# A change to a kernel

A Trainium2 kernel in Tile for eight cores. Each change is traced through the code before it is run; then its result is given, and at the end why.

## The inputs

From the reference program:

~~~python
D_MODEL = 1024
BATCH = 1
SEQ = 256
DEPTH = 1
D_MIX = D_MODEL
ATTN_WIDTH = D_MIX // 2
CONV_WIDTH = D_MIX - ATTN_WIDTH
N_HEADS = 8
HEAD_DIM = ATTN_WIDTH // N_HEADS
CONV_KERNEL = 31
MOBA_BLOCK = 256
MOBA_TOPK = 3
Q_CHUNK = 64
ROPE_THETA = 10000.0
D_FF = -(-8 * D_MODEL // (3 * 256)) * 256
EPS = 1e-6
D_IN = 3 * ATTN_WIDTH + 2 * CONV_WIDTH
kernel_name = "hymba_conformer_moba_swiglu"
_drawn_inputs = setup_float32
def setup_float32(seed: int = 0) -> dict:
    key = jax.random.key(0)
    ks = jax.random.split(key, 16)
    f32 = jnp.float32
    L = DEPTH
    def nrm(k, shape, scale):
        return jax.random.normal(k, shape, f32) * scale
    return {
        "x": jax.random.normal(ks[0], (BATCH, SEQ, D_MODEL), f32),
        "norm1_g": 1.0 + nrm(ks[1], (L, D_MODEL), 0.02),
        "w_in": nrm(ks[2], (L, D_MODEL, D_IN), D_MODEL ** -0.5),
        "glu_b": nrm(ks[3], (L, 2 * CONV_WIDTH), 0.02),
        "q_norm_g": 1.0 + nrm(ks[4], (L, HEAD_DIM), 0.02),
        "k_norm_g": 1.0 + nrm(ks[5], (L, HEAD_DIM), 0.02),
        "dw_w": nrm(ks[6], (L, CONV_KERNEL, CONV_WIDTH), CONV_KERNEL ** -0.5),
        "dw_b": nrm(ks[7], (L, CONV_WIDTH), 0.02),
        "conv_ln_g": 1.0 + nrm(ks[8], (L, CONV_WIDTH), 0.02),
        "conv_ln_b": nrm(ks[9], (L, CONV_WIDTH), 0.02),
        "w_out": nrm(ks[10], (L, D_MIX, D_MODEL), D_MIX ** -0.5),
        "norm2_g": 1.0 + nrm(ks[11], (L, D_MODEL), 0.02),
        "w_gate": nrm(ks[12], (L, D_MODEL, D_FF), D_MODEL ** -0.5),
        "w_up": nrm(ks[13], (L, D_MODEL, D_FF), D_MODEL ** -0.5),
        "w_down": nrm(ks[14], (L, D_FF, D_MODEL), D_FF ** -0.5),
    }
def setup_float32(seed=0):
    import zlib
    import numpy as np
    out = dict(_drawn_inputs(seed))
    spreads = {}
    factors = {'norm1_g': 4.977,
     'glu_b': 6.43,
     'q_norm_g': 8.0,
     'k_norm_g': 8.0,
     'dw_b': 9.299,
     'conv_ln_g': 19.186,
     'conv_ln_b': 19.161,
     'norm2_g': 4.096}
    for name, (base, spread) in spreads.items():
        noise = np.random.default_rng([zlib.crc32(name.encode()), seed]).standard_normal(out[name].shape)
        drawn = base * np.exp(spread * noise) if base else spread * noise
        out[name] = __import__('jax').numpy.asarray(drawn.astype(out[name].dtype))
    for name, factor in factors.items():
        out[name] = (out[name] * factor).astype(out[name].dtype)
    return out
def setup_inputs():
    return {k: jnp.asarray(v).astype(jnp.bfloat16) for k, v in setup_float32(0).items()}
~~~

## The kernel

This version passes the check below.

~~~python
import numpy as np
from concourse import mybir
import concourse.bass as bass
F32 = mybir.dt.float32
BF = mybir.dt.bfloat16
ALU = mybir.AluOpType
ACTF = mybir.ActivationFunctionType
AX = mybir.AxisListType
G = [list(range(8))]
ALLAX = ("core_a", "core_b", "hbm")
def input_shard_spec():
    return {
        "w_out": (None, None, ALLAX),
        "w_gate": (None, None, ALLAX),
        "w_up": (None, None, ALLAX),
        "w_down": (None, None, ALLAX),
        "dw_w": (None, None, ALLAX),
        "dw_b": (None, ALLAX),
        "conv_ln_g": (None, ALLAX),
        "conv_ln_b": (None, ALLAX),
        "norm2_g": (None, ALLAX),
    }
def _consts():
    pos = np.arange(256, dtype=np.float32)
    inv = (10000.0 ** (-np.arange(0, 64, 2, dtype=np.float32) / 64)).astype(np.float32)
    ang = pos[:, None] * inv[None, :]
    cos, sin = np.cos(ang), np.sin(ang)
    tab = np.stack([cos, -sin, sin], 1).reshape(2, 128, 3, 32).transpose(1, 0, 2, 3)
    return tab.reshape(128, 192)
def kernel(tc, ins, outs):
    nc = tc.nc
    cs_d = nc.inline_tensor(_consts(), name="c_cs")
    x = ins["x"][0]
    out = outs[0][0]
    w_in = ins["w_in"][0]
    sync = mybir.DependencyInfo(mybir.DependencyClass.Sync, mybir.DependencyReason.DATA)
    def after(later, earlier):
        tc.add_manual_dep(later.ins, earlier.ins.name, sync, reason="load placement")
    with tc.sbuf_pool(name="sb", bufs=1) as sb, tc.psum_pool(name="ps", bufs=1) as ps, \
            nc.allow_non_contiguous_dma(reason="column slices"):
        T = lambda shape, dt, name: sb.tile(shape, dt, name=name)
        def P(shape, dt, name, tag):
            return ps.tile(shape, dt, name=name, tag=tag, bufs=4 if tag == "mm" else 2)
        stg = [T([128, 9, 2], F32, f"stg{t}") for t in range(2)]
        SP = ((0, 64), (64, 64), (128, 128))
        mix = [T([128, 8, n], BF, f"mix{q}") for q, (_, n) in enumerate(SP)]
        h2 = [T([128, 8, 128], BF, f"h2_{t}") for t in range(2)]
        s2g = [T([128, 8, 1], F32, f"s2g{t}") for t in range(2)]
        ag = [[T([128, w, 128], BF, f"ag{t}{f}") for f, w in enumerate((8, 8, 6))] for t in range(2)]
        y = [T([128, 8, 128], BF, f"y{t}") for t in range(2)]
        shared = stg + s2g + mix + h2 + ag[0] + ag[1] + y
        xh = [T([128, 2, 512], BF, f"xh{c}") for c in range(2)]
        g1n = T([8, 128], BF, "g1n")
        win = [T([128, 8, 64], BF, f"win{b}") for b in range(5)]
        cs = T([128, 192], F32, "cs")
        gqk = T([128, 2, 64], BF, "gqk")
        dwn = T([31, 64], BF, "dwn")
        glun = T([2, 64], BF, "glun")
        dwbn = T([1, 64], BF, "dwbn")
        lnn = T([2, 64], BF, "lnn")
        g2n = T([1, 128], BF, "g2n")
        x_own = T([128, 2, 128], BF, "x_own")
        wout = T([128, 8, 128], BF, "wout")
        wg = T([128, 8, 352], BF, "wg")
        wu = T([128, 8, 352], BF, "wu")
        wd = T([128, 22, 128], BF, "wd")
        xr = x.rearrange("(t p) f -> p t f", p=128)
        wv = w_in.rearrange("(k p) (b f) -> p k b f", p=128, f=512)
        with tc.manual_schedule(), \
                tc.collective(replica_groups=G, shared_outs=[t[:] for t in shared], sems=15) as cc:
            *sem_st, sem_y0, sem_ya, sem_y1 = cc.sems
            sem_st, sem_q = sem_st[0:2], sem_st[2:]
            sem_m, sem_h, sem_s, sem_f = sem_q[0:3], sem_q[3:5], sem_q[5:3:-1], sem_q[6:10]
            def loads(items):
                done, todo, group = {}, [], []
                for k, (eng, tile, o, i) in enumerate(items):
                    if not isinstance(eng, tuple):
                        if group:
                            done[(s, 16 * len(group))] = group
                        s, group = tc.alloc_semaphore(f"ld_{tile.name}"), []
                    group.append(tile[:])
                    todo.append((eng[0] if isinstance(eng, tuple) else eng, o, i, s))
                done[(s, 16 * len(group))] = group
                with tc.tile_critical(done=done):
                    for eng, o, i, s in todo:
                        eng.dma_start(out=o, in_=i).then_inc(s, 16)
            def gather(dst, src, sem, pattern="R p f -> S p R f", **sizes):
                inc = cc.remote_dma_broadcast_einops(dst, src, remote_sem=sem, repeat=pattern, strict_dest=False,
                                                      sizes=sizes or None)
                cc.wait_inc(sem, inc, acquire=[dst])
            dum = T([128, 512], BF, "dum")
            nc.vector.memset(dum[:], 0.0)
            junk = T([1, 4], F32, "junk")
            nc.scalar.preload_act_table(ACTF.Exp)
            nc.scalar.dma_start(out=g1n[:], in_=ins["norm1_g"][0].rearrange("(k f) -> k f", f=128))
            for c in range(2):
                nc.sync.dma_start(out=xh[c][:], in_=xr[:, :, c * 512:(c + 1) * 512])
            nc.sync.dma_start(out=dwn[:], in_=ins["dw_w"][0])
            apid = nc.scalar.partition_id()
            for b in (4, 3):
                nc.scalar.dma_start(out=win[b][:], in_=wv[:, :, b, bass.ds(apid * 64, 64)])
            spid = nc.sync.partition_id()
            glu2 = ins["glu_b"][0].rearrange("(u f) -> u f", u=2)[:, bass.ds(spid * 64, 64)]
            wl = [(nc.sync, win[b], win[b][:], wv[:, :, b, bass.ds(spid * 64, 64)]) for b in range(3)]
            nc.sync.dma_start(out=glun[:], in_=glu2)
            nc.sync.dma_start(out=win[1][:], in_=wv[:, :, 1, bass.ds(spid * 64, 64)])
            loads(wl[0:1] + [((nc.sync,), dwbn, dwbn[:], ins["dw_b"][:, :])] + wl[2:3])
            nc.sync.dma_start(out=g2n[:], in_=ins["norm2_g"][:, :])
            for i, n in enumerate(("conv_ln_g", "conv_ln_b")):
                nc.sync.dma_start(out=lnn[i:i + 1, :], in_=ins[n][:, :])
            onesf = T([128, 128], F32, "ones")
            nc.gpsimd.memset(onesf[:], 1.0)
            ident = T([128, 128], BF, "ident")
            nc.gpsimd.affine_select(out=ident[:], in_=onesf[:], pattern=[[-1, 128]], compare_op=ALU.is_equal,
                                    fill=0.0, base=0, channel_multiplier=1)
            nc.gpsimd.dma_start(out=cs[:], in_=cs_d[:, :])
            for i, n in enumerate(("q_norm_g", "k_norm_g")):
                nc.gpsimd.dma_start(out=gqk[:, i, :], in_=ins[n][0].partition_broadcast(128))
            mask = T([128, 256], BF, "mask")
            nc.vector.memset(mask[:], 0.0)
            nc.gpsimd.affine_select(out=mask[:, 128:256], in_=mask[:, 0:128], pattern=[[-1, 128]],
                                    compare_op=ALU.is_ge, fill=-1e30, base=0, channel_multiplier=1)
            hsh = T([128, 288], BF, "hsh")
            nc.vector.memset(hsh[:, 0:30], 0.0)
            nc.vector.memset(hsh[:, 285:288], 0.0)
            for t in range(2):
                nc.vector.memset(stg[t][:, 8, 0:1], 0.0)
                nc.vector.memset(stg[t][:, 8, 1:2], 1e-6 / (2 ** 18 if t else 1))
            mhalf = T([128, 4], F32, "mhalf")
            nc.vector.memset(mhalf[:], -0.5)
            onecb = T([128, 1], BF, "onecb")
            nc.vector.memset(onecb[:], 1.0)
            onesr = T([1, 128], BF, "onesr")
            nc.vector.memset(onesr[:], 1.0)
            identf = T([128, 128], F32, "identf")
            nc.vector.tensor_copy(identf[:], ident[:])
            ident2 = T([128, 64], BF, "ident2")
            for h in range(2):
                hs = slice(64 * h, 64 * h + 64)
                nc.vector.tensor_copy(ident2[hs, :], ident[hs, hs])
            eps8 = T([128, 8], F32, "eps8")
            nc.vector.memset(eps8[:], 1e-6 / 8)
            warm = [0]
            def dummies(n, wp=None, tag="sm"):
                if wp is None:
                    warm[0] += 1
                    wp = P([128, 512], F32, f"warm{warm[0]}", tag)[:]
                for _ in range(n):
                    nc.tensor.matmul(wp, lhsT=dum[:, 0:128], rhs=dum[:, 0:wp.shape[-1]], start=True, stop=True)
            nc.sync.dma_start(out=x_own[:], in_=xr[:, :, bass.ds(spid * 128, 128)])
            wov = ins["w_out"][0].rearrange("(s r p) f -> s p r f", s=2, p=64)
            for s in range(2):
                nc.sync.dma_start(out=wout[64 * s:64 * s + 64], in_=wov[s])
            wgv = ins["w_gate"][0].rearrange("(k p) f -> p k f", p=128)
            wuv = ins["w_up"][0].rearrange("(k p) f -> p k f", p=128)
            nc.sync.dma_start(out=wg[:, 0:2], in_=wgv[:, 0:2])
            w0 = P([128, 512], F32, "w0", "mm")[:]
            dummies(5, w0)
            ssx = T([128, 2, 2], F32, "ssx")
            sqj = T([128, 2, 512], BF, "sqj")
            sqk = T([128, 2, 512], BF, "sqk")
            def squares(c):
                nc.scalar.activation(out=sqj[:, c], in_=xh[c][:, 0, :], func=ACTF.Square, scale=1.0 / 32,
                                     accum_out=ssx[:, 0, c:c + 1])
                nc.vector.scalar_tensor_tensor(out=sqk[:, c], in0=xh[c][:, 1, :], scalar=1.0 / 1024, in1=xh[c][:, 1, :],
                                               op0=ALU.mult, op1=ALU.mult, accum_out=ssx[:, 1, c:c + 1])
            g1p = P([128, 8], BF, "g1p", "sm")
            nc.tensor.transpose(g1p[:], g1n[:], ident[0:8, 0:8])
            sc1 = T([128, 8], F32, "sc1")
            xgT = T([128, 8, 256], BF, "xgT")
            xts = {}
            def xT(k):
                xts[k] = P([128, 2, 128], BF, f"xt{k}", {2: "sm", 3: "mm", 4: "mm", 5: "mm", 7: "sm"}.get(k, "xt"))[:]
                for t in range(2):
                    nc.tensor.transpose(xts[k][:, t, :], xh[k // 4][:, t, (k % 4) * 128:(k % 4) * 128 + 128], ident[:])
            def xev(k, eng):
                src = xts[k].rearrange("p t f -> p (t f)")
                if eng == "v":
                    nc.vector.tensor_scalar(out=xgT[:, k, :], in0=src, scalar1=sc1[:, k:k + 1], scalar2=None,
                                            op0=ALU.mult)
                else:
                    nc.scalar.activation(out=xgT[:, k, :], in_=src, func=ACTF.Copy, scale=sc1[:, k:k + 1])
            v1t = P([128, 16], F32, "v1t", "sm")
            v1p = v1t[:]
            squares(0)
            nc.vector.tensor_copy(sc1[:], g1p[:])
            xT(0)
            dummies(1, w0)
            for h in range(2):
                hs = slice(64 * h, 64 * h + 64)
                nc.tensor.matmul(v1t[hs, :], lhsT=dwn[:], rhs=ident[0:31, h:h + 31:2], start=True, stop=True)
            xT(1)
            xT(2)
            squares(1)
            xev(0, "v")
            sc2 = T([128, 16], F32, "sc2")
            nc.vector.tensor_scalar(out=sc2[:], in0=v1p, scalar1=0.5, scalar2=None, op0=ALU.mult)
            msx = T([128, 2], F32, "msx")
            nc.vector.scalar_tensor_tensor(out=msx[:], in0=ssx[:, :, 0], scalar=1e-6, in1=ssx[:, :, 1], op0=ALU.add,
                                           op1=ALU.add)
            rsx = T([128, 2], F32, "rsx")
            nc.gpsimd.tensor_tensor(out=rsx[:], in0=msx[:], in1=mhalf[:, 0:2], op=ALU.pow)
            dg = T([128, 16, 64], BF, "dg")
            def taps(eng, j0, j1):
                sh = [128, j1 - j0, 64]
                eng.tensor_tensor(out=dg[:, j0:j1], in0=ident2[:].unsqueeze(1).to_broadcast(sh),
                                  in1=sc2[:, j0:j1].unsqueeze(2).to_broadcast(sh), op=ALU.mult)
            xT(3)
            xev(1, "v")
            xT(4)
            xT(5)
            xev(2, "s")
            xev(3, "s")
            taps(nc.gpsimd, 5, 16)
            xT(6)
            xT(7)
            xev(4, "v")
            xev(5, "s")
            xev(6, "v")
            xev(7, "s")
            taps(nc.vector, 0, 5)
            rbp = P([128, 128], F32, "rbp", "sm")
            rbc = T([128, 128], F32, "rbc")
            ga = {u: P([128, 128], F32, f"ga{u}", "mm")[:] for u in (4, 3)}
            def glu(u, k):
                for t in range(2):
                    nc.tensor.matmul(ga[u][64 * t:64 * t + 64, :], lhsT=win[u][:, k, :],
                                     rhs=xgT[:, k, t * 128:(t + 1) * 128], start=(k == 0), stop=(k == 7))
            for k in range(5):
                glu(4, k)
            for t in range(2):
                nc.tensor.matmul(rbp[64 * t:64 * t + 64, :], lhsT=rsx[:, t:t + 1].to_broadcast([128, 64]),
                                 rhs=identf[:], start=True, stop=True)
            glu(4, 5)
            glu(4, 6)
            glu(4, 7)
            v1q = P([128, 2], F32, "v1q", "sm")
            for h in range(2):
                nc.tensor.matmul(v1q[64 * h:64 * h + 64, :], lhsT=glun[:], rhs=ident[0:2, 0:2], start=True, stop=True)
            for k in range(8):
                glu(3, k)
            nc.vector.tensor_copy(rbc[:], rbp[:])
            hgg, glb = (T([128, 1], F32, n) for n in ("hgg", "glb"))
            nc.scalar.mul(hgg[:], v1q[:, 1:2], 0.5)
            nc.scalar.copy(glb[:], v1q[:, 0:1])
            gsv = T([128, 128], F32, "gsv")
            nc.vector.tensor_tensor(out=gsv[:], in0=ga[4], in1=rbc[:], op=ALU.mult)
            th = T([128, 128], F32, "th")
            nc.scalar.activation(out=th[:], in_=gsv[:], func=ACTF.Tanh, scale=0.5, bias=hgg[:])
            asv = T([128, 128], F32, "asv")
            nc.vector.tensor_tensor(out=asv[:], in0=ga[3], in1=rbc[:], op=ALU.mult)
            th1 = T([128, 128], F32, "th1")
            nc.vector.tensor_scalar(out=th1[:], in0=th[:], scalar1=1.0, scalar2=None, op0=ALU.add)
            for t, o in ((0, 30), (1, 157)):
                hs = slice(64 * t, 64 * t + 64)
                nc.vector.scalar_tensor_tensor(out=hsh[hs, o:o + 128], in0=asv[hs], scalar=glb[hs], in1=th1[hs],
                                               op0=ALU.add, op1=ALU.mult)
            nc.vector.tensor_copy(hsh[64:128, 29:157], hsh[0:64, 30:158])
            nc.vector.tensor_copy(hsh[0:64, 158:286], hsh[64:128, 157:285])
            At = T([128, 2, 4, 32], F32, "At")
            Bt = T([128, 2, 2, 2, 32], F32, "Bt")
            tabs = cs[:, 0:192].rearrange("p (t c d) -> p t c d", t=2, c=3)
            g4 = gqk.rearrange("p i (s d) -> p (i s) d", s=2)
            nc.gpsimd.tensor_tensor(out=At[:], in0=tabs[:, :, 0, :].unsqueeze(2).to_broadcast([128, 2, 4, 32]),
                                    in1=g4.unsqueeze(1).to_broadcast([128, 2, 4, 32]), op=ALU.mult)
            for s in range(2):
                nc.gpsimd.tensor_tensor(out=Bt[:, :, :, s, :],
                                        in0=tabs[:, :, 1 + s, :].unsqueeze(2).to_broadcast([128, 2, 2, 32]),
                                        in1=gqk[:, :, 32 - 32 * s:64 - 32 * s].unsqueeze(1).to_broadcast([128, 2, 2, 32]),
                                        op=ALU.mult)
            qk = {i: P([128, 2, 64], F32, f"qk{i}", "mm")[:] for i in (1, 0)}
            for i in (1, 0):
                for t in range(2):
                    for k in range(8):
                        nc.tensor.matmul(qk[i][:, t, :], lhsT=xgT[:, k, t * 128:(t + 1) * 128], rhs=win[i][:, k, :],
                                         start=(k == 0), stop=(k == 7))
            v_ps = {}
            def value(t):
                v_ps[t] = P([128, 64], F32, f"v_ps{t}", "mm")[:]
                for k in range(8):
                    nc.tensor.matmul(v_ps[t], lhsT=xgT[:, k, t * 128:(t + 1) * 128], rhs=win[2][:, k, :],
                                     start=(k == 0), stop=(k == 7))
            s_ps = [P([128, 256], F32, f"s{t}", "mm") for t in range(2)]
            for t in range(2):
                n = 128 * (t + 1)
                nc.tensor.matmul(s_ps[t][:, 0:n], lhsT=ident[:], rhs=mask[:, 256 - n:256], start=True, stop=False)
            cv = [P([128, 64], F32, f"cv{t}", "xt")[:] for t in range(2)]
            for t in range(2):
                nc.tensor.matmul(cv[t], lhsT=onesr[:], rhs=dwbn[:], start=True, stop=False)
            for t in range(2):
                for j in range(16):
                    op = nc.tensor.matmul(cv[t], lhsT=hsh[:, 2 * j + 128 * t:2 * j + 128 * t + 128], rhs=dg[:, j, :],
                                          start=False, stop=(j == 15))
                    if j == (13, 15)[t]:
                        cvi = op
                for w, src, k0, k1 in (((wg, wgv, 2, 4),), ((wg, wgv, 4, 8), (wu, wuv, 0, 7)))[t]:
                    ld = nc.sync.dma_start(out=w[:, k0:k1], in_=src[:, k0:k1])
                    after(ld, cvi)
            sqd = T([128, 64], F32, "sqd")
            ssq = T([128, 2, 2], F32, "ssq")
            m1 = T([128, 2, 2, 64], F32, "m1")
            m2 = T([128, 2, 2, 2, 32], F32, "m2")
            m2f = m2[:].rearrange("p t i s d -> p t i (s d)")
            y4 = T([128, 2, 2], F32, "y4")
            r4 = T([128, 2, 2], F32, "r4")
            rk = T([128, 2, 64], F32, "rk")
            qkb = T([128, 2, 2, 64], BF, "qkb")
            def qk_squares(i):
                for t in range(2):
                    nc.scalar.activation(out=sqd[:], in_=qk[i][:, t, :], func=ACTF.Square, accum_out=ssq[:, i, t:t + 1])
            def qk_norm(i):
                return nc.vector.scalar_tensor_tensor(out=y4[:, i, :], in0=msx[:], scalar=64e-6, in1=ssq[:, i, :],
                                                      op0=ALU.mult, op1=ALU.add)
            def qk_pow(i):
                nc.gpsimd.tensor_tensor(out=r4[:, i, :], in0=y4[:, i, :], in1=mhalf[:, 0:2], op=ALU.pow)
            def rope_cos(i):
                return nc.vector.tensor_tensor(out=m1[:, :, i, :], in0=qk[i],
                                               in1=At[:, :, 2 * i:2 * i + 2, :].rearrange("p t s d -> p t (s d)"),
                                               op=ALU.mult)
            def rope_sin(i):
                qkh = qk[i].rearrange("p t (s d) -> p t s d", s=2)
                for s_ in range(2):
                    op = nc.vector.tensor_tensor(out=m2[:, :, i, s_, :], in0=qkh[:, :, 1 - s_, :],
                                                 in1=Bt[:, :, i, s_, :], op=ALU.mult)
                return op
            qk_squares(1)
            qk_squares(0)
            qk_norm(1)
            qk_pow(1)
            rope_cos(1)
            rope_sin(1)
            rope_cos(0)
            nc.vector.tensor_tensor(out=rk[:], in0=m1[:, :, 1, :], in1=m2f[:, :, 1, :], op=ALU.add)
            rope_sin(0)
            s4 = T([128, 2, 2], F32, "s4")
            csq = T([128, 2, 64], F32, "csq")
            cvs = T([128, 2, 64], F32, "cvs")
            for t in range(2):
                nc.scalar.activation(out=cvs[:, t, :], in_=cv[t], func=ACTF.Copy, scale=1.0 / 512,
                                     accum_out=s4[:, t, 0:1])
                nc.scalar.activation(out=csq[:, t, :], in_=cv[t], func=ACTF.Square,
                                           scale=512.0 ** -0.5 / (512.0 if t else 1.0),
                                           accum_out=s4[:, t, 1:2])
                gather(stg[t][:, 0:8], s4[:, t, :], sem_st[t])
            for t in range(2):
                nc.vector.tensor_scalar(out=qkb[:, t, 1, :], in0=rk[:, t, :], scalar1=r4[:, 1, t:t + 1], scalar2=8.0,
                                        op0=ALU.mult, op1=ALU.mult)
                nc.vector.tensor_tensor(out=qkb[:, t, 0, :], in0=m1[:, t, 0, :], in1=m2f[:, t, 0, :], op=ALU.add)
                if t == 0:
                    qk_norm(0)
                    qk_pow(0)
            wdv = ins["w_down"][0].rearrange("(p j) f -> p j f", j=22)
            v_sb = T([128, 2, 64], BF, "v_sb")
            qkT = [T([64, 2, 128], BF, f"qkT{t}") for t in range(2)]
            value(0)
            v2p = P([128, 4], F32, "v2p", "sm")
            nc.tensor.matmul(v2p[64:128, 0:2], lhsT=lnn[:], rhs=ident[0:2, 0:2], start=True, stop=True)
            nc.tensor.matmul(v2p[:, 3:4], lhsT=g2n[:], rhs=ident[0:1, 0:1], start=True, stop=True)
            hln = T([128, 2], F32, "hln")
            nc.scalar.mul(hln[64:128, :], v2p[64:128, 0:2], 0.5)
            g2 = T([128, 1], F32, "g2")
            nc.scalar.copy(g2[:], v2p[:, 3:4])
            for t in range(2):
                tq = P([64, 2, 128], BF, f"tq{t}", "sm")
                for i in range(2):
                    nc.tensor.transpose(tq[:, i, :], qkb[:, t, i, :], ident[:])
                nc.scalar.copy(qkT[t][:], tq[:])
            for t in range(2):
                for u in range(t + 1):
                    nc.tensor.matmul(s_ps[t][:, u * 128:u * 128 + 128], lhsT=qkT[t][:, 0, :], rhs=qkT[u][:, 1, :],
                                     start=False, stop=(u == t))
            value(1)
            nm = T([128, 2], F32, "nm")
            bs = T([128, 2], F32, "bs")
            smx = T([128, 2], F32, "smx")
            rc = T([128, 2], BF, "rc")
            pe = T([128, 3, 128], BF, "pe")
            pev = lambda tl, t: tl[:, t:2 * t + 1, :].rearrange("p b f -> p (b f)")
            def rowmax(t):
                nc.vector.tensor_reduce(out=nm[:, t:t + 1], in_=s_ps[t][:, 0:128 * (t + 1)], axis=AX.X, op=ALU.max,
                                        negate=True)
            def bias(t):
                nc.vector.tensor_tensor(out=bs[:, t:t + 1], in0=nm[:, t:t + 1], in1=r4[:, 0, t:t + 1], op=ALU.mult)
            def expo(t):
                nc.scalar.activation(out=pev(pe, t), in_=s_ps[t][:, 0:128 * (t + 1)], func=ACTF.Exp,
                                     scale=r4[:, 0, t:t + 1], bias=bs[:, t:t + 1], accum_out=smx[:, t:t + 1])
            mus = T([128, 2, 2], F32, "mus")
            ve = T([128, 2], F32, "ve")
            rl = T([128, 2], F32, "rl")
            m1s = T([128, 1], F32, "m1s")
            def moments(t):
                nc.vector.tensor_reduce(out=mus[:, t, :], in_=stg[t][:].rearrange("p r a -> p a r"), axis=AX.X, op=ALU.add)
            def variance(t, m):
                nc.vector.scalar_tensor_tensor(out=ve[:, t:t + 1], in0=m, scalar=m, in1=mus[:, t, 1:2],
                                               op0=ALU.mult, op1=ALU.subtract, reverse1=True)
                nc.gpsimd.tensor_tensor(out=rl[:, t:t + 1], in0=ve[:, t:t + 1], in1=mhalf[:, 0:1], op=ALU.pow)
            moments(0)
            nc.vector.tensor_scalar(out=v_sb[:, 0, :], in0=v_ps[0], scalar1=rsx[:, 0:1], scalar2=None, op0=ALU.mult)
            variance(0, mus[:, 0, 0:1])
            moments(1)
            rowmax(0)
            nc.scalar.mul(m1s[:], mus[:, 1, 0:1], 1.0 / 512)
            z = T([128, 2, 64], BF, "z")
            zA, zB = ([P([128, 128], F32, f"z{n}{t}", ("sm", "xt")[t]) for t in range(2)] for n in "AB")
            pt = T([128, 3, 128], BF, "pt")
            tz = T([128, 2, 128], F32, "tz")
            yh = T([128, 2, 128], F32, "yh")
            co = T([128, 2, 128], BF, "co")
            at_sb = T([64, 2, 128], BF, "at_sb")
            H = slice(64, 128)
            def zT(t):
                for zz in (zB, zA):
                    nc.tensor.matmul(zz[t][64:128, :], lhsT=z[:, t, :], rhs=ident[:], start=True, stop=True)
            def tanh(t):
                nc.scalar.activation(out=tz[H, t, :], in_=zA[t][H, :], func=ACTF.Tanh, scale=hln[H, 0:1],
                                     bias=hln[H, 1:2])
            def affine(t):
                nc.vector.tensor_scalar(out=yh[H, t, :], in0=zB[t][H, :], scalar1=hln[H, 0:1], scalar2=hln[H, 1:2],
                                        op0=ALU.mult, op1=ALU.add)
            def conv_out(t):
                return nc.vector.scalar_tensor_tensor(out=co[H, t, :], in0=tz[H, t, :], scalar=1.0, in1=yh[H, t, :],
                                                      op0=ALU.add, op1=ALU.mult)
            def probs(t):
                ptp = [P([128, 128], BF, f"ptp{t}{b}", "mm") for b in range(t + 1)]
                for b in range(t + 1):
                    nc.tensor.transpose(ptp[b][:], pe[:, t + b, :], ident[:])
                return ptp
            at = {}
            def attend(t):
                at[t] = P([64, 128], F32, f"attn{t}", "mm")[:]
                for b in range(t + 1):
                    nc.tensor.matmul(at[t], lhsT=v_sb[:, b, :], rhs=pt[:, t + b, :], start=(b == 0), stop=(b == t))
            rcb = T([64, 2, 128], F32, "rcb")
            def recip(t):
                with nc.allow_low_precision(reason="the divided values are rounded to bf16 as well"):
                    nc.vector.reciprocal(rc[:, t:t + 1], smx[:, t:t + 1])
            def spread(t, copy):
                rcp = P([64, 128], F32, f"rcp{t}", "mm")
                nc.tensor.matmul(rcp[:], lhsT=rc[:, t:t + 1].to_broadcast([128, 64]), rhs=ident[:], start=True, stop=True)
                return lambda: copy(rcb[:, t, :], rcp[:])
            def ratio(t):
                nc.vector.tensor_tensor(out=at_sb[:, t, :], in0=at[t], in1=rcb[:, t, :], op=ALU.mult)
            def norm(t):
                eng, src, mean = (nc.gpsimd, cvs[:, 1, :], m1s[:]) if t else (nc.vector, cv[0], mus[:, 0, 0:1])
                eng.tensor_scalar(out=z[:, t, :], in0=src, scalar1=mean, scalar2=rl[:, t:t + 1], op0=ALU.subtract,
                                  op1=ALU.mult)
            def part(q):
                p0, n = SP[q]
                return slice(p0 % 128, p0 % 128 + n), p0 // 128
            xo = [P([128, n], F32, f"xo{q}", "mm" if q == 2 else "sm")[:] for q, (_, n) in enumerate(SP)]
            def own(q):
                nc.tensor.matmul(xo[q], lhsT=x_own[:, part(q)[1], :], rhs=ident[:, part(q)[0]], start=True, stop=False)
            variance(1, m1s[:])
            bias(0)
            expo(0)
            norm(0)
            norm(1)
            rowmax(1)
            dummies(1, zB[0][:])
            dummies(1, zA[0][:])
            zT(0)
            ptp0 = probs(0)
            recip(0)
            bias(1)
            tanh(0)
            expo(1)
            spread0 = spread(0, nc.vector.tensor_copy)
            nc.scalar.activation(out=v_sb[:, 1, :], in_=v_ps[1], func=ACTF.Copy, scale=rsx[:, 1:2])
            affine(0)
            nc.vector.tensor_copy(pt[:, 0, :], ptp0[0][:])
            dummies(3, zA[1][:])
            attend(0)
            spread0()
            ld = nc.sync.dma_start(out=wu[:, 7:8], in_=wuv[:, 7:8])
            after(ld, conv_out(0))
            ratio(0)
            zT(1)
            ptp1 = probs(1)
            recip(1)
            own(0)
            own(1)
            tanh(1)
            spread1 = spread(1, nc.scalar.copy)
            nc.scalar.copy(pt[:, 1, :], ptp1[0][:])
            affine(1)
            nc.vector.tensor_copy(pt[:, 2, :], ptp1[1][:])
            spread1()
            conv_out(1)
            attend(1)
            dummies(2, zA[1][:])
            ratio(1)
            def pos(tile, q):
                p0, n = SP[q]
                return tile[:, p0 // 128, p0 % 128:p0 % 128 + n]
            def mix_send(q, conv):
                src = pos(co[H] if conv else at_sb, q)
                inc = cc.remote_dma_broadcast_einops(mix[q][H if conv else slice(0, 64)], src, remote_sem=sem_m[q],
                                                     repeat="R p f -> S p R f", strict_dest=False)
                if not conv:
                    cc.wait_inc(sem_m[q], 2 * inc, acquire=[mix[q][:]])
            mix_send(0, True)
            mix_send(0, False)
            mix_send(1, True)
            mix_send(1, False)
            mix_send(2, True)
            mix_send(2, False)
            x2g = T([128, 2, 128], BF, "x2g")
            x2s = T([128, 2, 128], BF, "x2s")
            x2b = T([128, 2, 128], BF, "x2b")
            s2 = T([128, 2], F32, "s2")
            def norm2(t):
                sp2 = P([128, 1], F32, f"sp2{t}", "sm" if t else "xt")
                nc.tensor.matmul(sp2[:], lhsT=x2s[:, t, :], rhs=onecb[:], start=True, stop=True)
                op = nc.vector.tensor_copy(s2[:, t:t + 1], sp2[:])
                inc = cc.remote_dma_broadcast_einops(s2g[t][:], s2[:, t:t + 1], remote_sem=sem_s[t],
                                                     repeat="R p f -> S p R f", strict_dest=False)
                cc.wait_inc(sem_s[t], (1 + t) * inc, acquire=[s2g[t][:]] + [h2[1][:]] * t)
                return op
            x2n = T([128, 2, 128], F32, "x2n")
            def project(q):
                for r in range(8):
                    nc.tensor.matmul(xo[q], lhsT=wout[:, r, :], rhs=mix[q][:, r, :], start=False, stop=(r == 7))
                nc.vector.tensor_scalar(out=pos(x2g, q), in0=xo[q], scalar1=g2[:], scalar2=None, op0=ALU.mult)
                half = part(q)[1]
                sem = sem_h[half]
                inc = cc.remote_dma_broadcast_einops(h2[half][:, :, part(q)[0]], pos(x2g, q), remote_sem=sem,
                                                     repeat="R p f -> S p R f", strict_dest=False)
                if q == 1:
                    cc.wait_inc(sem, 2 * inc, acquire=[h2[half][:]])
                nc.scalar.activation(out=pos(x2s, q), in_=xo[q], func=ACTF.Square)
            project(0)
            project(1)
            nc.scalar.activation(out=junk[:, 1:2], in_=tz[64:65, 1, 0:1], func=ACTF.Silu)
            own(2)
            dummies(2, tag="mm")
            s2i = norm2(0)
            ld = nc.sync.dma_start(out=wd[:, 0:8], in_=wdv[:, 0:8])
            after(ld, s2i)
            for q in range(2):
                nc.vector.tensor_copy(pos(x2b, q), xo[q])
            project(2)
            nc.scalar.copy(pos(x2b, 2), xo[2])
            def residual(t):
                xn = P([128, 128], F32, f"xn{t}", "mm" if t else "sm")
                nc.tensor.matmul(xn[:], lhsT=x2b[:, t, :], rhs=ident[:], start=True, stop=True)
                nc.scalar.copy(x2n[:, t, :], xn[:])
            FF = ((0, 8), (8, 8), (16, 6))
            gup, agi = {}, {}
            sil = T([128, 2, 352], F32, "sil")
            act = T([128, 2, 352], BF, "act")
            actT = T([128, 2, 3, 128], BF, "actT")
            wq = [w.rearrange("p k (q j) -> p k q j", j=22) for w in (wg, wu)]
            r2 = T([128, 2], F32, "r2")
            def gu(t, c, a, mid=None):
                j0, w = FF[c]
                gup[t, c, a] = P([128, 512], F32, f"gu{t}{c}{a}", "mm" if c else "xt")[:, 0:16 * w].rearrange(
                    "p (q j) -> p q j", j=w)
                for r in range(8):
                    nc.tensor.matmul(gup[t, c, a], lhsT=h2[t][:, r, :], rhs=wq[a][:, r, :, j0:j0 + w],
                                     start=(r == 0), stop=(r == 7))
                    if r == 5 and mid:
                        mid()
            def piece(t, f):
                j0, w = FF[f]
                fs = slice(16 * j0, 16 * (j0 + w))
                o, a = (v[:, t, fs].rearrange("p (q j) -> p q j", j=w) for v in (sil, act))
                nc.scalar.activation(out=o, in_=gup[t, f, 0], func=ACTF.Silu, scale=r2[:, t:t + 1])
                nc.vector.scalar_tensor_tensor(out=a, in0=gup[t, f, 1], scalar=r2[:, t:t + 1],
                                               in1=o, op0=ALU.mult, op1=ALU.mult)
            def turn(t, f):
                j0, w = FF[f]
                m = 16 * w
                tp = P([128, 128], BF, f"tp{t}{f}", "sm")
                nc.tensor.transpose(tp[0:m, :], act[:, t, 16 * j0:16 * (j0 + w)], ident[:])
                nc.vector.tensor_copy(actT[0:m, t, f, :], tp[0:m, :])
                sem = sem_f[0] if t == 0 else sem_f[1 + f]
                agi[sem] = agi.get(sem, 0) + cc.remote_dma_broadcast_einops(
                    ag[t][f][:], actT[0:m, t, f, :], remote_sem=sem, repeat="R (q j) f -> S (R q) j f",
                    sizes=dict(q=16, j=w), strict_dest=False)
                if (t, f) == (0, 2):
                    cc.wait_inc(sem, agi[sem], acquire=[a[:] for a in ag[0]])
                elif t == 1:
                    cc.wait_inc(sem, agi[sem], acquire=[ag[t][f][:]])
            def down(t, f, mid=None):
                if f == 0:
                    dn[t] = P([128, 128], F32, f"dn{t}", "xt")[:]
                j0, w = FF[f]
                for j in range(w):
                    if j == 3 and mid:
                        mid()
                    nc.tensor.matmul(dn[t], lhsT=ag[t][f][:, j, :], rhs=wd[:, j0 + j, :], start=(j0 + j == 0),
                                     stop=(j0 + j == 21))
            dn = {}
            ob = T([128, 2, 128], BF, "ob")
            ms2 = T([128, 2], F32, "ms2")
            ms8 = T([128, 2, 8], F32, "ms8")
            def row_scale(t):
                nc.vector.scalar_tensor_tensor(out=ms8[:, t, :], in0=s2g[t][:].rearrange("p r o -> p (r o)"),
                                               scalar=1.0 / 1024, in1=eps8[:], op0=ALU.mult, op1=ALU.add,
                                               accum_out=ms2[:, t:t + 1])
                nc.gpsimd.tensor_tensor(out=r2[:, t:t + 1], in0=ms2[:, t:t + 1], in1=mhalf[:, 0:1], op=ALU.pow)
            def late():
                s2i = norm2(1)
                for j0, j1 in ((8, 16), (16, 22)):
                    ld = nc.sync.dma_start(out=wd[:, j0:j1], in_=wdv[:, j0:j1])
                    after(ld, s2i)
            residual(0)
            row_scale(0)
            gu(0, 0, 0)
            gu(0, 0, 1, late)
            piece(0, 0)
            row_scale(1)
            gu(0, 1, 0)
            gu(0, 1, 1)
            piece(0, 1)
            gu(0, 2, 0, lambda: turn(0, 0))
            gu(0, 2, 1)
            turn(0, 1)
            piece(0, 2)
            gu(1, 0, 0)
            gu(1, 0, 1, lambda: turn(0, 2))
            piece(1, 0)
            gu(1, 1, 0)
            gu(1, 1, 1, lambda: turn(1, 0))
            piece(1, 1)
            gu(1, 2, 0)
            gu(1, 2, 1)
            turn(1, 1)
            piece(1, 2)
            down(0, 0)
            down(0, 1, lambda: turn(1, 2))
            residual(1)
            down(0, 2)
            nc.vector.tensor_tensor(out=ob[:, 0, :], in0=dn[0], in1=x2n[:, 0, :], op=ALU.add)
            gather(y[0][:], ob[:, 0, :], sem_y0)
            nc.sync.dma_start(out=out[0:128, :], in_=y[0][:].rearrange("p r f -> p (r f)"))
            for f in range(3):
                down(1, f)
            nc.vector.tensor_tensor(out=ob[:, 1, :], in0=dn[1], in1=x2n[:, 1, :], op=ALU.add)
            for u, sem in enumerate((sem_ya, sem_y1)):
                us = slice(64 * u, 64 * u + 64)
                gather(y[1][us], ob[us, 1, :], sem)
            for u in range(2):
                us = slice(64 * u, 64 * u + 64)
                (nc.sync if u else nc.gpsimd).dma_start(out=out[128 + 64 * u:192 + 64 * u, :], in_=y[1][us].rearrange("p r f -> p (r f)"))
~~~

## The check

Each version is built for the chip and then run in the instruction-level simulator with its race detector on. The run must end, and the outputs must be finite and agree with the reference within bounds. A version can fail by a data race, a semaphore race, a deadlock, NaN or inf, wrong values, a read of memory that it has not written, or a refusal by the build. The simulator fills memory that was never written with NaN and refuses most reads of bytes that still belong to an earlier tile. Tile gives a tile its slot at its first write; tiles of one tag take their slots in the order in which the code first writes them, while other ready work may be reordered; a deadlock over slots is found when the kernel is built. The race detector takes semaphore waits and drains, with what follows from them, as order. Queue order serves between TensorE's matmuls and transposes, except in the row-tile case below; on another engine it does not order a compute instruction's write after an earlier compute instruction's read, whatever the distance. It also counts as data races, when nothing orders them, two engines on one PSUM bank and 32-partition quadrant, reads included; two matmuls from different row tiles of one tiling mode into one bank and quadrant; and two Pool instructions in which different Q7 cores both read or both write the same 16 partitions, the cores being counted from each operand's start partition. A wait on an engine's compute instruction covers its earlier compute instructions. Most reads of SBUF or PSUM bytes last written under another tensor's name are refused, padding included.

## Change 1, to the kernel above

~~~diff
--- before.py
+++ after.py
@@ -1,6 +1,8 @@
 import numpy as np
 from concourse import mybir
 import concourse.bass as bass
+from concourse.libnrt import PhysicalAddress, get_dma_mask_from_physical
+from concourse.replica_groups import logical_to_physical_core_id
 F32 = mybir.dt.float32
 BF = mybir.dt.bfloat16
 ALU = mybir.AluOpType
@@ -67,8 +69,8 @@
         xr = x.rearrange("(t p) f -> p t f", p=128)
         wv = w_in.rearrange("(k p) (b f) -> p k b f", p=128, f=512)
         with tc.manual_schedule(), \
-                tc.collective(replica_groups=G, shared_outs=[t[:] for t in shared], sems=15) as cc:
-            *sem_st, sem_y0, sem_ya, sem_y1 = cc.sems
+                tc.collective(replica_groups=G, shared_outs=[t[:] for t in shared], sems=14) as cc:
+            *sem_st, sem_y0, sem_y1 = cc.sems
             sem_st, sem_q = sem_st[0:2], sem_st[2:]
             sem_m, sem_h, sem_s, sem_f = sem_q[0:3], sem_q[3:5], sem_q[5:3:-1], sem_q[6:10]
             def loads(items):
@@ -637,9 +639,15 @@
             for f in range(3):
                 down(1, f)
             nc.vector.tensor_tensor(out=ob[:, 1, :], in0=dn[1], in1=x2n[:, 1, :], op=ALU.add)
-            for u, sem in enumerate((sem_ya, sem_y1)):
-                us = slice(64 * u, 64 * u + 64)
-                gather(y[1][us], ob[us, 1, :], sem)
-            for u in range(2):
-                us = slice(64 * u, 64 * u + 64)
-                (nc.sync if u else nc.gpsimd).dma_start(out=out[128 + 64 * u:192 + 64 * u, :], in_=y[1][us].rearrange("p r f -> p (r f)"))
+            for arm in tc.SwitchCoreId([mybir.EngineType.Pool]):
+                rank = arm.logical % 8
+                phys = [logical_to_physical_core_id(arm.logical - rank + r, arm.node_id_4) for r in range(8)]
+                pa = PhysicalAddress.from_phys(phys[0])
+                masks = [get_dma_mask_from_physical(p, phys[0]) for p in phys]
+                for r in range(8):
+                    if r == rank:
+                        cc.remote_dma(y[1][:, r, :], ob[:, 1, :], remote_sem=sem_y1, pid=pa.pnc, routing_id=pa.rid,
+                                      dma_engine_mask=masks[r])
+                if rank == 0:
+                    cc.wait_inc(sem_y1, sum(bin(m).count("1") for m in masks), acquire=[y[1][:]])
+            nc.sync.dma_start(out=out[128:256, :], in_=y[1][:].rearrange("p r f -> p (r f)"))
~~~

### Trace

1. Hunks in the diff's order.
- Imports: `PhysicalAddress`, `get_dma_mask_from_physical` and `logical_to_physical_core_id` are added. No memory is touched.
- Collective: `sems=15` becomes 14, and `sem_ya` leaves the unpacking.
- Tail: two broadcasts of `ob[us, 1, :]` into `y[1][us]`, with their two waits, are removed, as are the two output DMAs (Pool for rows 128–191, SP for rows 192–255). In their place a Pool-only `tc.SwitchCoreId` sends `ob[:, 1, :]` by `cc.remote_dma` into `y[1][:, r, :]`, waits on `sem_y1` in one arm, and one SP DMA writes `out[128:256, :]`.
- No PSUM bank, tag, tile shape or SBUF size changes.

2. Semaphore count. Before, 15 handles less the three named ones gave `sem_st` 12 entries. Now 14 less two also gives 12. `sem_st[0:2]` is the first two, and `sem_q` is the other ten. `sem_m` is indices 0–2, `sem_h` is 3 and 4, `sem_q[5:3:-1]` is 5 then 4, and `sem_f` is 6–9. All earlier waits keep their handles: the sharing of index 4 between `sem_h[1]` and `sem_s[1]` is as before, with `(1 + t) * inc` at t = 1 counting it. `sem_ya` has no remaining use, so the name closes.

3. Shapes of the new transfer. `y[1]` is [128, 8, 128] bf16. `y[1][:, r, :]` is [128, 128] bf16, and `ob[:, 1, :]` is [128, 128] bf16. Dim 0 alone walks the partitions in both, each later run is 256 contiguous bytes, and neither side is PSUM. The output view is [128, 1024] into 128 rows of `out`. Sizes and dtypes agree.

4. Source order on the sending side. `nc.vector.tensor_tensor(out=ob[:, 1, :], ...)` writes all 128 partitions of half 1. The Pool sends read the same slice under the same tile name. Tile generates the semaphore from the VectorE write to the Pool DMA reading `ob`. The read is covered by its printed writer.

5. The arms run by hand. `rank = arm.logical % 8`, and `phys` lists eight physical cores. The destination is computed once: `pa = PhysicalAddress.from_phys(phys[0])`.
- Rank 0: the r loop passes the test only at r = 0, and sends to pid `pa.pnc`, column block 0 of core 0's `y[1]`.
- Rank 1: only r = 1 passes, and the send goes to the same `pa.pnc`, block 1 of core 0's `y[1]`.
- Rank 4: r = 4, block 4 of core 0.
- Rank 7: r = 7, block 7 of core 0.
Thus eight messages leave, and all eight name core 0 as destination. Their blocks are disjoint, 256 bytes per partition each at byte offsets 0, 256, …, 1792, so core 0's tile of 2048 bytes per partition is filled completely and without overlap.

6. Could the wait on core 0 be met too early? `cc.wait_inc(sem_y1, sum(bin(m).count("1") for m in masks), acquire=[y[1][:]])` waits for the sum over all eight masks, one count per engine bit. Each sender uses `masks[r]`, the mask of its own rank, and the sum runs over the same eight. The Trainium skill states for a local DMA that each participating engine posts a +1 after its data and that only the full count means all has landed. How `remote_dma` splits its increments over the mask is in library code not printed, so that stays undecided. On the printed arithmetic the target equals one increment per mask bit of all eight messages, which leaves no earlier value that meets it.

7. Is the output read on core 0 ordered after that wait? The wait sits in the Pool arm and acquires `y[1][:]`. The SP DMA after the switch reads `y[1]`, so Tile carries the dependency from the Pool block to SP. The removed Pool output DMA has no remaining reader or writer, and its removal drops no wait that this path needs. No race follows from the printed lines on core 0.

8. Now the other cores. Which line writes `y[1]` on core 3? Its uses are traced in the code:
- `y = [T([128, 8, 128], BF, f"y{t}") for t in range(2)]` allocates it with its own name.
- No memset or copy names `y[1]` anywhere.
- The old writers were `gather(y[1][us], ob[us, 1, :], sem)` for u = 0 and 1, broadcasts that delivered to all cores. Both are gone.
- The new writers all carry core 0's pid (step 5), including core 3's own message: it does not write its local `y[1][:, 3, :]`.
So on core 3 none of the 2048 bytes per partition of `y[1]` is ever written. The same holds for cores 1–7.

9. Do those cores read it? The line `nc.sync.dma_start(out=out[128:256, :], in_=y[1][:].rearrange("p r f -> p (r f)"))` stands outside the `for arm` loop and has no rank condition, so every core runs it. On cores 1–7 it reads 128 × 1024 elements that were never written under `y1`. The pool has `bufs=1` and each tile has a separate name, so an aliased earlier tile does not supply data. If the bytes were fresh, the simulator's fill makes them NaN.

10. Could a missing wait hang those cores instead? Ranks 1–7 skip `wait_inc`, and `sem_y1` on them receives nothing, so neither side is left pending. They proceed to the SP DMA at once. `acquire` in the rank 0 arm may satisfy the builder's bookkeeping that `y[1]` has a writer, so the build need not see the gap. At run time on core 3 that arm is not taken.

11. Half 0 for comparison: `gather(y[0][:], ob[:, 0, :], sem_y0)` is still a broadcast to every core, so rows 0–127 are right on all eight. The two halves now differ: half 0 is replicated and half 1 is complete on core 0 only. Whether the check reads the output of one core or of all is not printed. The read itself of unwritten SBUF takes place on seven cores in any case.

12. Weighing. Semaphore handles, shapes, block offsets and the ordering on core 0 close by printed lines. The increment count and the helper calls rest on unseen code. The certain defect, on every schedule, is that cores 1–7 read all of `y[1]` with no writer. It is met at the SP output DMA, before any comparison. NaN in the output rows would be its consequence only if the read were let through, so it is ranked after the read. A pass remains possible only if the check looks at core 0 alone and tolerates the read elsewhere. The forecast is a read of never-written memory.

Verdict before the run: it reads memory that it has not written, or goes out of bounds (chance of passing: 23 in 100).

### Result

The version read memory that it had not written, or went out of bounds.

~~~text
concourse.bass_interp.WorkerFailure: Worker process crashed during simulation: 2 (exit code 1), 3 (exit code 1), 4 (exit code 1), 5 (exit code 1), 6 (exit code 1), 7 (exit code 1)
Worker 2 raised RuntimeError: Attempt to read data for sbuf tensor y1_116 (id: 22) accessed memory that's uninitialized
(The other workers' errors are in this exception's `raised`, and on stderr.)
~~~

## Trying a fix

Steps 8 and 9 found this: `y1_116`, id 22, in Worker 2's message is `y[1]`, unwritten beyond core 0. Every core still stores `out`, so each rank must send its block to all eight and announce its own masks' sum.

~~~diff
--- before.py
+++ after.py
@@ -643,11 +643,9 @@
                 rank = arm.logical % 8
                 phys = [logical_to_physical_core_id(arm.logical - rank + r, arm.node_id_4) for r in range(8)]
-                pa = PhysicalAddress.from_phys(phys[0])
-                masks = [get_dma_mask_from_physical(p, phys[0]) for p in phys]
+                masks = [get_dma_mask_from_physical(p, phys[rank]) for p in phys]
                 for r in range(8):
-                    if r == rank:
-                        cc.remote_dma(y[1][:, r, :], ob[:, 1, :], remote_sem=sem_y1, pid=pa.pnc, routing_id=pa.rid,
-                                      dma_engine_mask=masks[r])
-                if rank == 0:
-                    cc.wait_inc(sem_y1, sum(bin(m).count("1") for m in masks), acquire=[y[1][:]])
+                    pa = PhysicalAddress.from_phys(phys[r])
+                    cc.remote_dma(y[1][:, rank, :], ob[:, 1, :], remote_sem=sem_y1, pid=pa.pnc, routing_id=pa.rid,
+                                  dma_engine_mask=get_dma_mask_from_physical(phys[rank], phys[r]))
+                cc.wait_inc(sem_y1, sum(bin(m).count("1") for m in masks), acquire=[y[1][:]])
             nc.sync.dma_start(out=out[128:256, :], in_=y[1][:].rearrange("p r f -> p (r f)"))
~~~

Each core now receives eight disjoint 256-byte blocks per partition, which fill `y[1]`, and its SP store waits for the count that its arm announces. The main risk is that count: the masks for other destinations and one increment per mask bit rest on helpers not printed, and the first run may have hidden an error there. Eight sends per arm may also meet a build limit. No tile space changes. Chance of passing: 62 in 100.

The patched version passed the check.

The run confirms that the sends to all eight cores and each arm's announced count close the fault, though the patched version was not run on a chip. The try is loose where it says that the SP store waits for the count that its own arm announces: the store comes after the join, so it waits for the largest count over the arms, and the join pads any smaller count up to it. It cures the fault, but gives up delivery to core 0 alone: 64 messages leave instead of eight. The cause's "each rank must send its block to all eight" is too strong: a store on core 0 alone would also remove the read; no run tested that.

## Why change 1 failed

By default `cc.wait_inc` only declares a count. A read, after the join, of a buffer named in `acquire` waits for the largest count over the arms, and the join pads the other arms up to it. On cores 1 to 7 of the failing version the read was thus released by padding, with no data behind it: order cannot stand in for a writer. Before the change, the two `gather(y[1][us], ob[us, 1, :], sem)` broadcasts gave every core that writer. The rule on never-written memory comes from the check's text.

The message lists workers 2 to 7; why worker 8 is absent is not shown.

On a chip (not run), cores 1 to 7 of the failing version would copy whatever their `y[1]` then held into rows 128 to 255 of their output, while core 0's data is untouched.

The trace in hindsight. Step 8 decided it, with step 9's unconditional read. Step 7 is false in "The wait sits in the Pool arm", as is step 1 where it says that the switch waits on `sem_y1` in one arm: `cc.wait_inc` by default executes nothing there, and the SP read after the join is what waits. Step 10 is false in "They proceed to the SP DMA at once": that read waits for the largest arm's count, which the join's padding supplies. For the same reason its statement that `sem_y1` on ranks 1–7 receives nothing is false: no message raises it there, but the padding does. Steps 9 and 11 say seven cores; the message lists six, and worker 8 stays unexplained. Step 6 rested on unprinted library code; the patched version passes with the same rule of one count per mask bit, in the simulator only and with masks taken for every destination. Step 11's doubt about which cores' outputs are compared stays open, since the patched version fills `y[1]` on all eight.

To carry over. When a broadcast to all cores is replaced by sends to one core, check every later read of the destination that all cores still execute, and find its writer on each of the other cores; a declared count padded at the join supplies none.
